# A change to a kernel

A Trainium2 kernel in raw Bass. Each change is traced through the code before it is run; then its result is given, and at the end why.

## The inputs

From the reference program:

~~~python
D_MODEL = 1024
BATCH = 1
SEQ = 512
DEPTH = 1
GRID_W = 64
CTX_LEN = 256
N_MIXERS = 2
N_A_LAYERS = (DEPTH + N_MIXERS - 1) // N_MIXERS
N_B_LAYERS = DEPTH // N_MIXERS
POOL_WINDOWS = (2, 4, 8, 16)
POOL_GROUPS = 4
POOL_GROUP_DIM = D_MODEL // POOL_GROUPS
NA_HEADS = 16
NA_HEAD_DIM = D_MODEL // NA_HEADS
WIN_H = 8
WIN_W = 16
COL_BAND = 2 * WIN_W
D_FF = 2816
CONV_W = 3
ADA_CHUNKS = 6
EPS = 1e-6
NEG_INF = -1e30
DEPTH_2 = 2
CHUNK = 64
Q_BLOCK = 128
N_HEADS = 16
HEAD_DIM = 64
D_ATT = N_HEADS * HEAD_DIM
SSM_GROUP = 16
D_SSM = D_MODEL
N_GROUPS = D_SSM // SSM_GROUP
STATE = 64
_FF_RAW = -(-8 * D_MODEL // 3)
D_FF_2 = -(-_FF_RAW // 256) * 256
N_FOX = (DEPTH_2 + 1) // 2
N_S5 = DEPTH_2 // 2
DT_MIN = 1e-3
DT_MAX = 1e-1
_drawn_inputs = setup_inputs
def setup_inputs(seed=0):
    out = dict(first_inputs(seed))
    for name, value in second_inputs(seed + 1).items():
        if name != "x":
            out[name + "_2"] = value
    return out
def setup_inputs(seed=0):
    import zlib
    import numpy as np
    out = dict(_drawn_inputs(seed))
    spreads = {}
    factors = {'ffn_conv_b': 3.846,
     'fox_q_gain_2': 4.061,
     'fox_k_gain_2': 4.102,
     's5_lam_re_2': 200.0,
     'mix_post_gain_2': 2.757,
     'ffn_post_gain_2': 3.717,
     's5_log_dt_2': 37.28,
     's5_lam_im_2': 34.456,
     's5_b_re_2': 48.048,
     's5_b_im_2': 48.224,
     's5_c_re_2': 48.864,
     's5_c_im_2': 48.12}
    for name, (base, spread) in spreads.items():
        noise = np.random.default_rng([zlib.crc32(name.encode()), seed]).standard_normal(out[name].shape)
        drawn = base * np.exp(spread * noise) if base else spread * noise
        out[name] = jnp.asarray(drawn.astype(out[name].dtype))
    for name, factor in factors.items():
        out[name] = (out[name] * factor).astype(out[name].dtype)
    return out
~~~

## The kernel

This version passes the check below. Parts that the changes do not touch are left out, as marked.

~~~python
from contextlib import ExitStack
import numpy as np
import concourse.bass as bass
from concourse import mybir
P = 128
F32 = mybir.dt.float32
F32R = mybir.dt.float32r
BF16 = mybir.dt.bfloat16
ALU = mybir.AluOpType
ACT = mybir.ActivationFunctionType
D = 1024
T = 512
TB = T // P
KT = D // P
# ... lines 15 to 28 left out
BLK = 8
NBLK = T // BLK
# ... lines 31 to 40 stand in the diff
        "ffn_pre_0", "ffn_pre_1", "ffn_post_0", "ffn_post_1", "s5_d"]
VCOL = {name: KT * i for i, name in enumerate(VECS)}
# ... lines 43 to 64 left out
S_GLU = S_S5I + KT
# ... lines 66 to 70 left out
def landed_table():
    total, table = [0] * RING, []
    for n in range(SLOTS):
        parts = 1
        for first in (S_DN1, S_DN2, S_DN3):
            if first <= n < first + DNS and (n - first) % HALF_DN == SPLIT_PAIR:
                parts = 2
        total[n % RING] += 16 * parts
# ... lines 79 to 85 stand in the diff
TABLE_SLOT = [4 * t for t in range(4)]
class Tally:
    def __init__(self, eng, sem):
        self.eng, self.sem, self.n = eng, sem, 0
    def add(self, ins):
        ins.then_inc(self.sem, 1)
        self.n += 1
    def settle(self):
        self.eng.wait_ge(self.sem, self.n)
def build(nc, dram, out):
    with ExitStack() as ctx:
# ... lines 97 to 104 left out
        def sb(name, shape, dt=F32):
            return at(name, shape, dt, region(int(np.prod(shape)) * (2 if dt == BF16 else 4) // 4))
        def sem(name):
            return ctx.enter_context(nc.semaphore(name))
        xt = sb("xt", [TB, D])
        h_at = region(2 * KT * T)
        hh = at("hh", [KT, T], F32R, h_at)
        hl = at("hl", [KT, T], F32R, h_at + 4 * KT * T)
# ... lines 113 to 153 left out
        NPW = BLK + 1
        pw_re = sb("pw_re", [PAIRS, NPW])
        pw_im = sb("pw_im", [PAIRS, NPW])
        pwn_im = sb("pwn_im", [PAIRS, NPW])
        pwr_re = sb("pwr_re", [PAIRS, BLK])
# ... lines 159 to 165 stand in the diff
        def in_hid(name, shape, dt, col):
            assert col + int(np.prod(shape)) <= HT * 2 * T, name
            return at(name, shape, dt, hid_at + 4 * col)
# ... lines 169 to 187 left out
        s5s = in_hid("s5s", [20, PAIRS], F32, 13 * D)
# ... lines 189 to 218 left out
        QW = NPW * CH
        KPAD = (BLK - 1) * CH
        KW = KPAD + P
# ... lines 222 to 226 left out
        q_tab = in_h("q_tab", [2, 4, QW], F32, 4 * D)
        prod = in_h("prod", [4, QW], F32, 4 * D + 8 * QW)
        prod_b = in_h("prod_b", [PAIRS, CH], F32, 4 * D + 8 * QW)
        btc = in_h("btc", [2, 4, CH], F32, 4 * D + 12 * QW)
# ... lines 231 to 253 stand in the diff
        c_in = sem("c_in")
        rc_zero = sem("rc_zero")
# ... lines 256 to 325 left out
        q_out = sem("q_out")
        w1_out = sem("w1_out")
        k_out = sem("k_out")
# ... lines 329 to 349 left out
        pth_done = sem("pth_done")
        pt_done = sem("pt_done")
# ... lines 352 to 366 stand in the diff
        out_half = sem("out_half")
        ye_done = sem("ye_done")
        yh_done = sem("yh_done")
        y_done = sem("y_done")
        sig_done = sem("sig_done")
# ... lines 372 to 379 left out
        def rows(g):
            return slice(STATE * (g % 2), STATE * (g % 2) + STATE)
        def by_half(g):
            return 4 * (g % 2) + g // 2
# ... lines 384 to 393 left out
        def h_view(h, q, b, half):
            tiles = h[:, 4 * half:4 * half + 4, :]
            if q == 3:
                return tiles.rearrange("p k (s j) -> p k s j", s=BLK)[:, :, :, CH * b:CH * b + CH]
            return tiles[:, :, P * b:P * b + P]
        def t_view(src, q):
# ... lines 400 to 405 stand in the diff
            return y.rearrange("p (s j) -> p s j", s=BLK)
        @block.sync
        def _(sp):
# ... lines 409 to 411 left out
            def load_fm(n, src):
                ring_free(n)
                sp.dma_start(raw[:, n % RING, :], src).then_inc(raw_full[n % RING], 16)
# ... lines 415 to 443 left out
            def load_gains(q):
                if POST[q]:
                    sp.wait_ge(yb_done, 4 * q)
                    sp.dma_start(gpost[:, :], gain_row(POST[q])).then_inc(gain_in, 16)
                if PRE[q]:
                    sp.wait_ge(h_tok, 8 * q)
                    sp.dma_start(gpre[:, :], gain_row(PRE[q])).then_inc(gain_in, 16)
            sp.dma_start(csil[:, :], dram["c"].to_broadcast([P, D])).then_inc(c_in, 16)
# ... lines 452 to 455 left out
            sp.dma_start(rcnt[:, :, PAD:PAD + T], dram["rcnt"].unsqueeze(0).to_broadcast([P, 4, T])).then_inc(rcnt_in, 16)
# ... lines 457 to 465 left out
            for k, name in enumerate(("s5_lam_re", "s5_lam_im")):
                sp.dma_start(s5s[:, k, :], dram[name]).then_inc(s5_small, 16)
            for h in range(2):
                sp.dma_start(s5s[STATE * h:STATE * h + STATE, 2, :],
                             dram["s5_log_dt"][h:h + 1, :].to_broadcast([STATE, PAIRS])).then_inc(s5_small, 16)
            for g in range(8):
                sp.dma_start(d16[0:CH, g, :], dram["vec"][CH * g:CH * g + CH, vcols("s5_d")]).then_inc(s5_small, 16)
# ... lines 473 to 483 left out
            def tables_at(idx, first, t0):
                for t in range(4):
# ... lines 486 to 497 stand in the diff
            def down_loads(first, dn, t0=None):
# ... lines 499 to 508 left out
            for idx in range(1, KT):
                load_pairs(S_V, idx, v_src[2])
                if idx == RING - 1:
                    sp.wait_ge(wf_zero, 1)
                    for c in range(0, P, 2 * HEADS):
                        sp.dma_start(wf_raw[:, :, c:c + HEADS], dram["fox_f"]).then_inc(wf_in, 16)
# ... lines 515 to 525 stand in the diff
                    load_gains(3)
# ... lines 527 to 529 left out
            def w1_load(i):
                if i >= 2:
# ... lines 532 to 548 stand in the diff
            def u_read(i):
                sp.wait_ge(u_out, 16 * (i + 1))
                if i >= 2:
                    sp.wait_ge(st_mm, i - 1)
                sp.dma_start(ub[:, i, :].rearrange("p (g j) -> p g j", g=8),
# ... lines 554 to 562 stand in the diff
                for g in range(8):
                    sp.dma_start(yfm[CH * g:CH * g + CH, i, :].rearrange("c (s j) -> c s j", s=BLK), src[g])\
                      .then_inc(y_in[i % 4], 16)
# ... lines 566 to 598 stand in the diff
                load_pairs(S_S5O, idx, dram["s5_w"][2 * KT:3 * KT])
# ... lines 600 to 610 left out
        def _(act):
            own = Tally(act, act_own)
            def hi(n):
                if n >= SLOTS:
                    return
                act.wait_ge(raw_full[n % RING], RAW_LANDED[n])
                if n < S_UP1:
                    act.wait_ge(pool_ws, n + 1)
                act.activation(w_hi[:, n % RING, :], raw[:, n % RING, :], ACT.Copy).then_inc(hi_done, 1)
# ... lines 620 to 622 left out
            def bc_copy(i, dst, b0):
                act.wait_ge(bc_mm, i + 1)
                for h in range(2):
                    act.activation(dst[:, HALF * h:HALF * h + HALF], bank[b0 + h][:, :], ACT.Copy).then_inc(bc_done, 1)
# ... lines 627 to 633 left out
            def evict_h(q, b):
                for h in range(2):
                    act.wait_ge(t_mm, 8 * q + 2 * b + h + 1)
                    src = bank_a(q, 2 * (b % 2) + h)[:, :]
                    act.activation(h_view(hh, q, b, h), t_view(src, q), ACT.Copy).then_inc(hh_done, 1)
            def boundary(q, first):
                for b in range(TB):
# ... lines 641 to 655 left out
                    if b == 3:
                        hi(first + 1)
                    if b:
# ... lines 659 to 665 stand in the diff
                                           accum_out=ss_x[:, b:b + 1]))
# ... lines 667 to 674 left out
            def out_half(q, b):
                act.wait_ge(t_mm, 8 * q + 2 * b + 1)
                src = bank_a(q, 2 * (b % 2))[:, :]
                act.activation(of[:, 0:4, P * b:P * b + P], src.rearrange("p (k t) -> p k t", k=4), ACT.Copy)\
                   .then_inc(of_act, 1)
            def conv_up(first, f, base):
                for j in range(HT):
# ... lines 682 to 694 left out
                    act.activation(scr[:, 1, :], scr[:, 0, :], ACT.Gelu_apprx_tanh).then_inc(act_done, 1)
# ... lines 696 to 704 left out
            def store_tables(i, b0):
                flat = "p a b -> p (a b)"
# ... lines 707 to 713 stand in the diff
                for t in range(2):
                    act.activation(kt[0:CH, 4 * t:4 * t + 4, KPAD:KW],
# ... lines 716 to 733 left out
            def s5_small_functions(part):
                if part == 1:
                    act.wait_ge(s5_small, 16 * 12)
                    act.activation(s5s[:, 3, :], s5s[:, 2, :], ACT.Exp).then_inc(s5_act, 1)
                if part == 2:
                    act.wait_ge(s5_par, 1)
                    act.activation(s5s[:, 6, :], s5s[:, 4, :], ACT.Exp).then_inc(s5_act, 1)
                if part == 3:
                    act.wait_ge(s5_par, 2)
                    act.activation(s5s[:, 9, :], s5s[:, 7, :], ACT.Sin).then_inc(s5_act, 1)
                    act.activation(s5s[:, 10, :], s5s[:, 8, :], ACT.Sin).then_inc(s5_act, 1)
            def startup():
# ... lines 746 to 755 left out
                act.activation(vec_t[0:ADA_B, :], bank[0][0:ADA_B, 0:P], ACT.Copy).then_inc(vec_done, 1)
# ... lines 757 to 797 left out
            def values_out(f, n):
                act.wait_ge(slot_mm, n + 1)
                for b in range(TB):
                    src = (bank_a(1, b) if f == 0 else bank_b(1, b))[:, :].rearrange("p (j c) -> p j c", j=4)
                    act.activation(vo_hi[:, 4 * f + 1:4 * f + 5, P * b:P * b + P], src, ACT.Copy).then_inc(vv_hi, 1)
            def fox():
# ... lines 804 to 819 left out
                for i in range(-1, KT):
# ... lines 821 to 842 left out
                    if nxt is not None:
# ... lines 844 to 853 left out
                        act.activation(gsig[:, nxt % 2, :], bank[0][:, :], ACT.Sigmoid).then_inc(g_done, 1)
# ... lines 855 to 860 left out
                hi(S_UP2)
                boundary(2, S_UP2)
# ... lines 863 to 906 stand in the diff
                    hi(S_GLU + m + 5)
# ... lines 908 to 923 left out
        def _(dve):
            own = Tally(dve, dve_own)
            def lo(n):
                if n >= SLOTS:
                    return
                dve.wait_ge(hi_done, n + 1)
                dve.tensor_tensor(w_lo[:, n % RING, :], raw[:, n % RING, :], w_hi[:, n % RING, :].bitcast(F32),
                                  ALU.subtract).then_inc(lo_done, 1)
            def tt(out_, a, b, op):
                own.add(dve.tensor_tensor(out_, a, b, op))
                own.settle()
            def ts(out_, a, s1, s2, op0, op1=None):
                own.add(dve.tensor_scalar(out_, a, s1, s2, op0) if op1 is None else
                        dve.tensor_scalar(out_, a, s1, s2, op0, op1))
                own.settle()
# ... lines 939 to 947 left out
            def low_h(q, b):
                for h in range(2):
                    dve.wait_ge(hh_done, 8 * q + 2 * b + h + 1)
                    src = bank_a(q, 2 * (b % 2) + h)[:, :]
                    dve.tensor_tensor(h_view(hl, q, b, h), t_view(src, q), h_view(hh, q, b, h).bitcast(F32),
                                      ALU.subtract).then_inc(hl_done, 1)
            def out_half(q, b):
                dve.wait_ge(t_mm, 8 * q + 2 * b + 2)
                src = bank_a(q, 2 * (b % 2) + 1)[:, :]
# ... lines 957 to 1022 left out
            def diagonal(dst, cols):
                shape = [P, KT, P]
# ... lines 1025 to 1081 left out
            def start_tables(t0):
                dve.wait_ge(slot_mm, S_DN1 if t0 == 0 else S_DN2)
                own.add(dve.memset(kt[0:CH, :, 0:KPAD], 0.0))
                if t0 == 0:
# ... lines 1086 to 1092 stand in the diff
                for part, other, op in ((0, 1, ALU.subtract), (1, 0, ALU.add)):
                    own.add(dve.tensor_tensor(bt[:, part, :, :], zr, b_raw[:, part, :, :], ALU.mult))
# ... lines 1095 to 1117 stand in the diff
                    dve.wait_ge(rt_mm, i)
                    dve.wait_ge(q_out, 16 * i)
# ... lines 1120 to 1127 left out
                dve.sem_inc(r_done, 1)
# ... lines 1129 to 1133 left out
                dve.sem_inc(q_done, 1)
            def skip_taps(i):
                shape = [CH, 2, 4, CH]
# ... lines 1137 to 1226 left out
            def fox():
# ... lines 1228 to 1281 left out
                for idx in range(5, KT):
                    lo(S_FO + idx)
# ... lines 1284 to 1314 stand in the diff
                z = sg[:, m % 2, :]
                own.add(dve.tensor_tensor(by_block(z), by_block(z), by_place(yfm[:, m, :]), ALU.mult))
                own.settle()
                own.add(dve.tensor_copy(z_hi[:, m, :], z))
# ... lines 1319 to 1330 stand in the diff
                for idx in range(5, KT):
                    lo(S_S5O + idx)
# ... lines 1333 to 1335 left out
            def startup():
# ... lines 1337 to 1343 left out
                dve.sem_inc(consts, 1)
# ... lines 1345 to 1363 left out
                dve.tensor_tensor(band_lo[:, :, :, :], band_f[:, :, :, :], band_hi[:, :, :, :].bitcast(F32),
                                  ALU.subtract).then_inc(bandl_done, 1)
# ... lines 1366 to 1414 left out
        def _(pool):
            own = Tally(pool, pool_own)
            def tt(out_, a, b, op):
                own.add(pool.tensor_tensor(out_, a, b, op))
                own.settle()
            def ts(out_, a, s1, s2, op0, op1=None):
                own.add(pool.tensor_scalar(out_, a, s1, s2, op0) if op1 is None else
                        pool.tensor_scalar(out_, a, s1, s2, op0, op1))
                own.settle()
# ... lines 1424 to 1428 left out
            pool.sem_inc(ident_done, 1)
# ... lines 1430 to 1436 left out
            pool.sem_inc(ident_done, 1)
            pool.wait_ge(rcnt_in, 16)
            for v, blk in enumerate((0, 1, 3)):
# ... lines 1440 to 1447 left out
                    own.settle()
# ... lines 1449 to 1454 stand in the diff
                pool.wait_ge(s5_act, 1)
                tt(v(4), lam_re, dt, ALU.mult)
                pool.sem_inc(s5_par, 1)
# ... lines 1458 to 1468 left out
                ts(v(8), v(12), -1.0, float(np.pi / 2), ALU.mult, ALU.add)
                pool.sem_inc(s5_par, 1)
# ... lines 1471 to 1476 stand in the diff
                    n = dst.stop - dst.start
                    m_re = pw_re[:, :, mul:mul + 1].to_broadcast([P, PAIRS, n])
                    m_im = pw_im[:, :, mul:mul + 1].to_broadcast([P, PAIRS, n])
                    t1 = s5t[:, 0, 0:PAIRS * n].rearrange("p (a b) -> p a b", b=n)
                    t2 = s5t[:, 1, 0:PAIRS * n].rearrange("p (a b) -> p a b", b=n)
# ... lines 1482 to 1499 left out
                tt(v(13), v(11), lam_im, ALU.mult)
                tt(v(12), v(12), v(13), ALU.subtract)
# ... lines 1502 to 1507 stand in the diff
        @block.tensor
        def _(pe):
# ... lines 1510 to 1513 left out
            def fm_part(n, dst, rh, rl, k0, k1):
                s = n % RING
                for k in range(k0, k1):
                    mm = passes(dst, w_hi[:, s, P * k:P * k + P], w_lo[:, s, P * k:P * k + P], rh[:, k, :], rl[:, k, :],
                                k == 0, k == KT - 1)
                return mm
            def fm_slot(n, dst, rh, rl):
                pe.wait_ge(lo_done, n + 1)
                fm_part(n, dst, rh, rl, 0, KT).then_inc(slot_mm, 1)
            def tm_part(n, k, b, dst, ah, al, first, last):
# ... lines 1524 to 1526 left out
                cols = slice(P * b, P * b + P)
                return passes(dst, ah[:, cols], al[:, cols], wh, wl, first, last)
            def transpose_block(q, b):
                for h in range(2):
# ... lines 1531 to 1543 left out
                    for k in range(4):
                        cols = slice(P * (4 * h + k), P * (4 * h + k) + P)
                        src = xt[:, b, cols] if q == LAST else htok[:, b % 2, cols]
# ... lines 1547 to 1841 left out
            def states(i):
                p = i % 2
# ... lines 1844 to 1850 stand in the diff
                        mm = pe.matmul(bank[6 + p][rows(g), c:c + NBLK], w1[:, p, t, g // 2, rows(g)],
# ... lines 1852 to 1887 stand in the diff
                first_slot(3, S_S5I, bank[4][:, :])
                for i in range(1, KT):
                    if i >= 2:
                        pe.wait_ge(ut_done, i - 1)
# ... lines 1892 to 1911 stand in the diff
                for m in range(RING, KT):
                    glu_part([m], 0, KT)
                for idx in range(4):
                    n = S_S5O + idx
                    pe.wait_ge(lo_done, n + 1)
                    pe.wait_ge(sig_done, 4)
# ... lines 1918 to 1923 left out
                pe.wait_ge(sig_done, KT)
# ... lines 1925 to 2005 left out
~~~

## The check

Each version is built for the chip and then run in the instruction-level simulator with its race detector on. The run must end, and the outputs must be finite and agree with the reference within bounds. A version can fail by a data race, a semaphore race, a deadlock, NaN or inf, wrong values, a read of memory that it has not written, or a refusal by the build. The simulator fills memory that was never written with NaN and refuses most reads of bytes that still belong to an earlier tile.

## Change 1, to the kernel above

~~~diff
--- before.py
+++ after.py
@@ -31,10 +31,8 @@
 CH = 16
 GROUPS = D // CH
 PAIRS = GROUPS // 2
-HPAIRS = PAIRS // 2
 STATE = 64
-LEVELS = 3
-Q2S = 3
+TABS = 4
 HALF = T
 VECS = ["mix_pre_g", "mix_post_g", "ffn_pre_g", "ffn_post_g", "pool_scale",
         "mix_pre_0", "mix_pre_1", "mix_post_0", "mix_post_1",
@@ -79,7 +77,7 @@
         table.append(total[n % RING])
     return table
 RAW_LANDED = landed_table()
-BANK_B = [0, 0, 4, 4, 4, 4]
+BANK_B = [0, 0, 4, 4, 0, 0]
 POST = [None, None, "mix_post_0", "ffn_post_0", "mix_post_1", "ffn_post_1"]
 PRE = [None, "mix_pre_0", "ffn_pre_0", "mix_pre_1", "ffn_pre_1", None]
 LAST = 5
@@ -159,7 +157,10 @@
         pwr_im = sb("pwr_im", [PAIRS, BLK])
         z_re = sb("z_re", [PAIRS])
         z_im = sb("z_im", [PAIRS])
-        factors = sb("factors", [LEVELS + 1, 3, PAIRS])
+        turn8 = sb("turn8", [2, PAIRS])
+        mag8 = sb("mag8", [PAIRS])
+        turn_new = sb("turn_new", [2, 2, NBLK])
+        turn_t = sb("turn_t", [2, 2, NBLK // 2])
         d16 = sb("d16", [8, KT])
         selcol = sb("selcol", [HEADS])
         junk = sb("junk", [2, HALF], BF16)
@@ -231,23 +232,26 @@
         kt = in_h("kt", [8, KW], F32, 4 * D + 12 * QW + 8 * CH)
         dd = in_h("dd", [8, CH], F32, 4 * D + 12 * QW + 8 * CH + 8 * KW)
         us = in_hid("us", [KT, T], F32, 0)
+        ye = in_hid("ye", [KT, T], F32, 0)
         yfm = in_hid("yfm", [KT, T], F32, 0)
         ub = in_hid("ub", [KT, T], F32, 4 * D)
         z_hi = in_hid("z_hi", [KT, T], F32R, 4 * D)
-        xs = in_hid("xs", [2, 2, HPAIRS, NBLK], F32, 8 * D)
+        xs = in_hid("xs", [4, 2, 4, NBLK], F32, 8 * D)
+        turn = in_hid("turn", [2, 2, 4 * NBLK], F32, 10 * D)
+        t_same = in_hid("t_same", [2, 4 * NBLK], F32, 11 * D)
+        t_cross = in_hid("t_cross", [2, 4 * NBLK], F32, 11 * D + T)
         z_lo = in_hid("z_lo", [KT, T], F32R, 8 * D)
         w1 = in_hid("w1", [2, 2, 4, P], F32, 12 * D)
-        ye = in_hid("ye", [4, T], F32, 12 * D)
-        w3 = in_hid("w3", [2, 8, P], F32, 14 * D)
-        q2 = in_hid("q2", [Q2S, 2, 4, QW], F32, 16 * D)
-        terms = in_hid("terms", [2, 2, HPAIRS, NBLK // 2], F32, 16 * D + Q2S * 8 * QW)
+        w3 = in_hid("w3", [TABS, 8, P], F32, 14 * D)
         sg = in_hid("sg", [2, T], F32, 14 * D)
+        q2 = in_hid("q2", [TABS, 2, 4, P], F32, 18 * D)
         gain_dram = nc.dram_tensor("gain_scratch", (ADA_B, P), F32, kind="Internal").ap()
         w1_dram = nc.dram_tensor("w1_scratch", (KT, P, 8 * P), F32, kind="Internal").ap()
-        k_dram = nc.dram_tensor("k_scratch", (KT, CH, 8, KW), F32, kind="Internal").ap()
+        w3_dram = nc.dram_tensor("w3_scratch", (KT, P, 8, P), F32, kind="Internal").ap()
+        turn_dram = nc.dram_tensor("turn_scratch", (KT, P, 2, 4, NBLK), F32, kind="Internal").ap()
         u_dram = nc.dram_tensor("u_scratch", (KT, P, T), F32, kind="Internal").ap()
         y_dram = nc.dram_tensor("y_scratch", (KT, P, T), F32, kind="Internal").ap()
-        q_dram = nc.dram_tensor("q_scratch", (KT, P, 8 * QW), F32, kind="Internal").ap()
+        q_dram = nc.dram_tensor("q_scratch", (KT, P, 8, P), F32, kind="Internal").ap()
         bank = [ctx.enter_context(nc.psum_tensor(f"bank{i}", [P, T], F32)) for i in range(8)]
         small_in = sem("small_in")
         x_in = sem("x_in")
@@ -352,15 +356,18 @@
         pv_mm = sem("pv_mm")
         o_done = sem("o_done")
         w1_in = [sem("w1_in0"), sem("w1_in1")]
-        w3_in = [sem("w3_in0"), sem("w3_in1")]
-        q2_in = [sem(f"q2_in{p}") for p in range(Q2S)]
+        w3_in = [sem(f"w3_in{p}") for p in range(TABS)]
+        q2_in = [sem(f"q2_in{p}") for p in range(TABS)]
+        turn_in = [sem("turn_in0"), sem("turn_in1")]
+        turn_new_done = sem("turn_new_done")
+        turn_out = sem("turn_out")
+        rotated = sem("rotated")
         ub_in = [sem(f"ub_in{i}") for i in range(2)]
         u_out = sem("u_out")
-        y_out = sem("y_out")
+        y_out = [sem("y_out0"), sem("y_out1")]
         y_in = [sem(f"y_in{i}") for i in range(4)]
         ut_done = sem("ut_done")
         st_mm = sem("st_mm")
-        xs_done = sem("xs_done")
         rec_done = sem("rec_done")
         w3_mm = sem("w3_mm")
         out_mm = sem("out_mm")
@@ -400,6 +407,8 @@
             if q == 3:
                 return src.rearrange("p (k j s) -> p k s j", k=4, s=BLK)
             return src.rearrange("p (k t) -> p k t", k=4)
+        def glu_bank(m):
+            return bank[(m + 4) % 8]
         def by_block(y):
             return y.rearrange("p (j s) -> p s j", s=BLK)
         def by_place(y):
@@ -486,12 +495,15 @@
                     i = t0 + t
                     if idx == TABLE_SLOT[t] + 6:
                         sp.wait_ge(q_done, i + 1)
-                        sp.dma_start(q_dram[i], q_tab[:, :, :, :].rearrange("p a b c -> p (a b c)")).then_inc(q_out, 16)
+                        sp.dma_start(q_dram[i], q_tab[:, :, :, CH:QW].rearrange("p a b c -> p (a b) c")).then_inc(q_out, 16)
                     if idx == TABLE_SLOT[t] + 10:
                         sp.wait_ge(w1_done, 2 * i + 2)
                         sp.dma_start(w1_dram[i], w1_new[:, :, :, :].rearrange("p a b c -> p (a b c)")).then_inc(w1_out, 16)
                         sp.wait_ge(kd_done, i + 1)
-                        sp.dma_start(k_dram[i], kt[0:CH, :, :]).then_inc(k_out, 16)
+                        rows_of = w3_dram[i].rearrange("(c s) g m -> s c g m", s=BLK)
+                        for s in range(BLK):
+                            at_s = KPAD - CH * s
+                            sp.dma_start(rows_of[s], kt[0:CH, :, at_s:at_s + P]).then_inc(k_out, 16)
             def load_s5_matrices():
                 sp.dma_start(b_raw[:, :, :, :], dram["s5_b"]).then_inc(s5_big, 16)
                 sp.dma_start(cc[:, :, :, :], dram["s5_c"]).then_inc(s5_big, 16)
@@ -515,11 +527,19 @@
                         sp.dma_start(bf_col[c:c + HEADS, :], dram["fox_bf"]).then_inc(wf_in, 16)
                 if idx == RING + 1:
                     load_gains(2)
+            def turn_store(n):
+                if n % 2 == 0:
+                    k = n // 2
+                    sp.wait_ge(turn_new_done, k + 1)
+                    sp.dma_start(turn_dram[k // 2][:, :, 2 * (k % 2):2 * (k % 2) + 2, :], turn_new[:, :, :, :])\
+                      .then_inc(turn_out, 16)
             for j in range(KT):
                 for t, part in enumerate((0, 1, 3)):
                     load_fm(S_QKG + 3 * j + t, dram["fox_in"][4 * j + part])
+                    turn_store(3 * j + t)
             for idx in range(KT):
                 load_pairs(S_FO, idx, dram["fox_out"])
+                turn_store(3 * KT + idx)
             for n in range(UPS):
                 load_fm(S_UP2 + n, dram["up2"][n])
                 if n == RING + 1:
@@ -532,17 +552,20 @@
                     sp.wait_ge(st_mm, i - 1)
                 sp.dma_start(w1[:, i % 2, :, :, :].rearrange("p a b c -> p (a b c)"), w1_dram[i])\
                   .then_inc(w1_in[i % 2], 16)
+            def turn_load(i):
+                if i >= 2:
+                    sp.wait_ge(rec_done, i - 1)
+                sp.dma_start(turn[:, i % 2, :, :].rearrange("p t c -> p (t c)"),
+                             turn_dram[i].rearrange("p t r j -> p (t r j)")).then_inc(turn_in[i % 2], 16)
             def w3_load(i):
-                if i >= 2:
-                    sp.wait_ge(w3_mm, i - 1)
-                for s in range(BLK):
-                    sp.dma_start(w3[s::BLK, i % 2, :, :], k_dram[i][:, :, KPAD - CH * s:KPAD - CH * s + P])\
-                      .then_inc(w3_in[i % 2], 16)
+                if i >= TABS:
+                    sp.wait_ge(w3_mm, i - TABS + 1)
+                sp.dma_start(w3[:, i % TABS, :, :], w3_dram[i]).then_inc(w3_in[i % TABS], 16)
             def q2_load(i):
-                if i >= Q2S:
-                    sp.wait_ge(out_mm, i - Q2S + 1)
-                sp.dma_start(q2[:, i % Q2S, :, :, :].rearrange("p a b c -> p (a b c)"), q_dram[i])\
-                  .then_inc(q2_in[i % Q2S], 16)
+                if i >= TABS:
+                    sp.wait_ge(out_mm, i - TABS + 1)
+                sp.dma_start(q2[:, i % TABS, :, :, :].rearrange("p a b c -> p (a b) c"), q_dram[i])\
+                  .then_inc(q2_in[i % TABS], 16)
             def u_write(i):
                 sp.wait_ge(ut_done, i + 1)
                 sp.dma_start(u_dram[i], us[:, i, :]).then_inc(u_out, 16)
@@ -554,9 +577,9 @@
                              u_dram[i].rearrange("(g c) (s j) -> (c s) g j", c=CH, s=BLK)).then_inc(ub_in[i % 2], 16)
             def y_write(i):
                 sp.wait_ge(ye_done, i + 1)
-                sp.dma_start(y_dram[i], ye[:, i % 4, :]).then_inc(y_out, 16)
+                sp.dma_start(y_dram[i], ye[:, i, :]).then_inc(y_out[i % 2], 16)
             def y_read(i):
-                sp.wait_ge(y_out, 16 * (i + 1))
+                sp.wait_ge(y_out[i % 2], 16 * (i // 2 + 1))
                 if i >= 4:
                     sp.wait_ge(yh_done, i - 3)
                 src = y_dram[i].rearrange("(s c) (g j) -> g c s j", c=CH, g=8)
@@ -566,33 +589,46 @@
             for idx in range(1, RING):
                 load_fm(S_S5I + idx, dram["s5_w"][idx])
             sp.wait_ge(slot_mm, S_S5I)
-            sp.wait_ge(k_out, 16 * KT)
+            sp.wait_ge(k_out, 16 * BLK * KT)
+            sp.wait_ge(turn_out, 16 * PAIRS // 2)
             sp.wait_ge(w1_out, 16 * KT)
             sp.wait_ge(q_out, 16 * KT)
             for i in range(2):
                 w1_load(i)
-                w3_load(i)
+                turn_load(i)
             for i in range(KT):
                 load_fm(S_S5I + RING + i, dram["s5_w"][RING + i])
                 u_write(i)
-                if 2 <= i < 6:
+                if i % 2 == 0:
+                    w3_load(i // 2)
+                else:
+                    q2_load(i // 2)
+                u_read(i)
+                if i >= 2:
                     w1_load(i)
-                    w3_load(i)
-                u_read(i)
-                if i == 2:
-                    load_gains(4)
+                    turn_load(i)
                 if i == 5:
-                    w1_load(6)
-                if i in (3, 4, 6):
-                    q2_load((3, 4, 6).index(i))
-            w1_load(7)
+                    y_write(0)
+                    y_write(1)
+                    y_read(0)
+                    y_read(1)
+            w3_load(4)
+            w3_load(5)
+            q2_load(4)
+            y_write(2)
+            y_write(3)
+            y_read(2)
+            y_read(3)
             w3_load(6)
             w3_load(7)
-            for i in range(KT):
+            for i in range(5, KT):
+                q2_load(i)
+            load_gains(4)
+            for i in (4, 6):
                 y_write(i)
-                if i + Q2S < KT:
-                    q2_load(i + Q2S)
+                y_write(i + 1)
                 y_read(i)
+                y_read(i + 1)
             for m in range(RING, KT):
                 load_fm(S_GLU + m, dram["s5_w"][KT + m])
             for idx in range(KT):
@@ -659,7 +695,7 @@
                         if b == 1 and q in (1, 3):
                             act.wait_ge(w1_out, 16 * 4 * (q // 2 + 1))
                             act.wait_ge(q_out, 16 * 4 * (q // 2 + 1))
-                            act.wait_ge(k_out, 16 * 4 * (q // 2 + 1))
+                            act.wait_ge(k_out, 16 * BLK * 4 * (q // 2 + 1))
                         evict_h(q, b - 1)
                     act.wait_ge(x_done, TB * q + b + 1)
                     own.add(act.activation(junk_h[:, :], xt[:, b, :], ACT.Square, scale=1 / 32,
@@ -707,7 +743,7 @@
                 act.wait_ge(rt_mm, i + 1)
                 if i % 4:
                     act.wait_ge(w1_out, 16 * i)
-                    act.wait_ge(k_out, 16 * i)
+                    act.wait_ge(k_out, 16 * BLK * i)
                 for t in range(2):
                     act.activation(w1_new[:, t, :, :].rearrange(flat), bank[b0 + t][:, :], ACT.Copy).then_inc(w1_done, 1)
                 act.wait_ge(k_mm, i + 1)
@@ -863,44 +899,40 @@
             def evict_u(i):
                 act.wait_ge(slot_mm, S_S5I + i + 1)
                 act.activation(us[:, i, :], bank[4 + i % 2][:, :], ACT.Copy).then_inc(ut_done, 1)
-            def evict_states(i):
-                act.wait_ge(st_mm, i + 1)
-                dst = xs[:, i // 4, :, 4 * (i % 4):4 * (i % 4) + 4, :].rearrange("p t r j -> p t (r j)")
-                act.activation(dst, bank[6 + i % 2][:, :].rearrange("p (t c) -> p t c", t=2), ACT.Copy).then_inc(xs_done, 1)
             def gelu(i):
                 act.wait_ge(out_mm, i + 1)
-                if i >= 4:
-                    act.wait_ge(y_out, 16 * (i - 3))
-                act.activation(ye[:, i % 4, :], bank[i][:, :], ACT.Gelu_apprx_tanh).then_inc(ye_done, 1)
+                act.wait_ge(u_out, 16 * (i + 1))
+                act.activation(ye[:, i, :], bank[i % 4][:, :], ACT.Gelu_apprx_tanh).then_inc(ye_done, 1)
             def high_y(i):
                 act.wait_ge(y_in[i % 4], 16 * BLK * (i // 4 + 1))
                 act.activation(hh[:, i, :], yfm[:, i, :], ACT.Copy).then_inc(yh_done, 1)
-            def half_out(i0):
-                gelu(i0)
-                gelu(i0 + 1)
-                high_y(i0)
-                gelu(i0 + 2)
-                high_y(i0 + 1)
-                gelu(i0 + 3)
-                high_y(i0 + 2)
-                high_y(i0 + 3)
             def gate(m):
                 act.wait_ge(slot_mm, S_GLU + m + 1)
                 if m >= 2:
                     act.wait_ge(z_done, m - 1)
-                act.activation(by_block(sg[:, m % 2, :]), by_place(bank[m][:, :]), ACT.Sigmoid).then_inc(sig_done, 1)
+                act.activation(by_block(sg[:, m % 2, :]), by_place(glu_bank(m)[:, :]), ACT.Sigmoid).then_inc(sig_done, 1)
             def s5():
-                for i in range(KT):
+                for i in range(6):
                     hi(S_S5I + i + LEAD)
                     evict_u(i)
-                    if i >= 2:
-                        evict_states(i - 2)
-                evict_states(KT - 2)
+                gelu(0)
+                gelu(1)
+                hi(S_GLU + 1)
+                evict_u(6)
+                hi(S_GLU + 2)
+                evict_u(7)
+                high_y(0)
+                high_y(1)
                 hi(S_GLU + 3)
-                evict_states(KT - 1)
+                gelu(2)
+                gelu(3)
                 hi(S_GLU + 4)
-                half_out(0)
-                half_out(4)
+                high_y(2)
+                high_y(3)
+                for i in range(4, KT):
+                    gelu(i)
+                for i in range(4, KT):
+                    high_y(i)
                 prime(ACT.Sigmoid)
                 for m in range(KT):
                     gate(m)
@@ -1086,7 +1118,6 @@
                     dve.wait_ge(s5_par, 3)
                     own.add(dve.tensor_copy(pwr_re[:, :, :], pw_re[:, :, 0:BLK][:, :, ::-1]))
                     own.add(dve.tensor_copy(pwr_im[:, :, :], pw_im[:, :, 0:BLK][:, :, ::-1]))
-                    scan_factors()
                 dve.wait_ge(s5_big, 32 if t0 == 0 else 64)
                 zr = z_re[:, :].unsqueeze(2).to_broadcast([P, PAIRS, CH])
                 zi = z_im[:, :].unsqueeze(2).to_broadcast([P, PAIRS, CH])
@@ -1095,23 +1126,6 @@
                     own.add(dve.tensor_tensor(prod_b[:, :, :], zi, b_raw[:, other, :, :], ALU.mult))
                     own.settle()
                     tt(bt[:, part, :, :], bt[:, part, :, :], prod_b[:, :, :], op)
-            def scan_factors():
-                def fac(e, part):
-                    return factors[:, e, part, :]
-                own.add(dve.tensor_copy(fac(0, 0), pw_re[:, :, BLK]))
-                own.add(dve.tensor_copy(fac(0, 1), pwn_im[:, :, BLK]))
-                own.add(dve.tensor_copy(fac(0, 2), pw_im[:, :, BLK]))
-                own.settle()
-                for e in range(1, LEVELS + 1):
-                    before = fac(e - 1, 0), fac(e - 1, 2)
-                    own.add(dve.tensor_tensor(fac(e, 0), before[0], before[0], ALU.mult))
-                    own.add(dve.tensor_tensor(fac(e, 1), before[1], before[1], ALU.mult))
-                    own.add(dve.tensor_tensor(fac(e, 2), before[0], before[1], ALU.mult))
-                    own.settle()
-                    tt(fac(e, 0), fac(e, 0), fac(e, 1), ALU.subtract)
-                    own.add(dve.tensor_scalar(fac(e, 1), fac(e, 2), -2.0, None, ALU.mult))
-                    own.settle()
-                    ts(fac(e, 2), fac(e, 2), 2.0, None, ALU.mult)
             def tables(i):
                 if i % 4:
                     dve.wait_ge(k_mm, i)
@@ -1284,31 +1298,36 @@
                 early_half(2)
                 lo(S_UP2)
                 boundary(2, S_UP2)
-            def mac(half, first, step, n, e):
-                def at_blocks(j):
-                    return xs[:, half, :, :, j:j + (n - 1) * step + 1:step]
-                hs = slice(HPAIRS * half, HPAIRS * half + HPAIRS)
-                now, before = at_blocks(first), at_blocks(first - 2 ** e)
-                real, cross = terms[:, 0, :, :, 0:n], terms[:, 1, :, :, 0:n]
-                f0 = factors[:, e, 0, hs].unsqueeze(1).unsqueeze(3).to_broadcast([P, 2, HPAIRS, n])
-                own.add(dve.tensor_tensor(real, f0, before, ALU.mult))
+            def recurrence(i):
+                p, x = i % 2, xs[:, i % 4, :, :, :].rearrange("p t r j -> p t (r j)")
+                b = bank[6 + p][:, :].rearrange("p (t c) -> p t c", t=2)
+                shape = [P, 2, 4 * NBLK]
+                cos = turn[:, p, 0, :].unsqueeze(1).to_broadcast(shape)
+                sin = turn[:, p, 1, :].unsqueeze(1).to_broadcast(shape)
+                same, cross = t_same[:, :, :], t_cross[:, :, :]
+                dve.wait_ge(st_mm, i + 1)
+                dve.wait_ge(turn_in[p], 16 * (i // 2 + 1))
+                own.add(dve.tensor_tensor(same, b, cos, ALU.mult))
+                own.add(dve.tensor_tensor(cross, b[:, ::-1, :], sin, ALU.mult))
+                own.settle()
+                dve.sem_inc(rotated, 1)
+                own.add(dve.tensor_tensor(same[:, 0, :], same[:, 0, :], cross[:, 0, :], ALU.add))
+                own.add(dve.tensor_tensor(same[:, 1, :], same[:, 1, :], cross[:, 1, :], ALU.subtract))
+                own.settle()
                 for t in range(2):
-                    f = factors[:, e, 1 + t, hs].unsqueeze(2).to_broadcast([P, HPAIRS, n])
-                    own.add(dve.tensor_tensor(cross[:, t, :, :], f, before[:, 1 - t, :, :], ALU.mult))
-                own.settle()
-                tt(real, real, cross, ALU.add)
-                tt(now, now, real, ALU.add)
-            def recurrence(half):
-                dve.wait_ge(xs_done, 4 * half + 4)
-                for e in range(LEVELS):
-                    mac(half, 2 ** (e + 1) - 1, 2 ** (e + 1), NBLK >> (e + 1), e)
-                    if half == 0 and e:
-                        lo(S_GLU + e)
-                top_step = 2 ** LEVELS
-                for j in range(2 * top_step - 1, NBLK, top_step):
-                    mac(half, j, top_step, 1, LEVELS)
-                for e in reversed(range(LEVELS)):
-                    mac(half, 3 * 2 ** e - 1, 2 ** (e + 1), (NBLK >> (e + 1)) - 1, e)
+                    for r in range(4):
+                        cols = slice(NBLK * r, NBLK * r + NBLK)
+                        decay = mag8[:, 4 * i + r:4 * i + r + 1].to_broadcast([P, NBLK])
+                        own.add(dve.tensor_tensor_scan(cross[:, t, cols], decay, same[:, t, cols], 0.0, ALU.mult, ALU.add))
+                own.settle()
+                if i >= 4:
+                    dve.wait_ge(out_mm, i - 3)
+                own.add(dve.tensor_tensor(same, cross, cos, ALU.mult))
+                own.add(dve.tensor_tensor(x, cross[:, ::-1, :], sin, ALU.mult))
+                own.settle()
+                own.add(dve.tensor_tensor(x[:, 0, :], same[:, 0, :], x[:, 0, :], ALU.subtract))
+                own.add(dve.tensor_tensor(x[:, 1, :], same[:, 1, :], x[:, 1, :], ALU.add))
+                own.settle()
                 dve.sem_inc(rec_done, 1)
             def gate(m):
                 dve.wait_ge(sig_done, m + 1)
@@ -1319,12 +1338,14 @@
                 own.settle()
                 dve.tensor_tensor(z_lo[:, m, :], z, z_hi[:, m, :].bitcast(F32), ALU.subtract).then_inc(z_done, 1)
             def s5():
-                for i in range(6):
+                for i in range(KT):
                     lo(S_S5I + i + LEAD)
-                recurrence(0)
+                    if i >= 2:
+                        recurrence(i - 2)
                 lo(S_GLU + 3)
-                recurrence(1)
+                recurrence(KT - 2)
                 lo(S_GLU + 4)
+                recurrence(KT - 1)
                 for m in range(KT):
                     gate(m)
                     lo(S_GLU + m + 5)
@@ -1449,6 +1470,50 @@
                 inner = band_f[:, v, :, PAD:PAD + P]
                 tt(inner, inner, ident[:, :].unsqueeze(1).to_broadcast([P, 4, P]), ALU.subtract)
             pool.sem_inc(band_done, 1)
+            def unit_turn():
+                v = lambda k: s5s[:, k, :]
+                tt(mag8[:, :], v(6), v(6), ALU.mult)
+                tt(v(11), v(10), v(10), ALU.mult)
+                tt(v(12), v(9), v(9), ALU.mult)
+                tt(v(13), v(10), v(9), ALU.mult)
+                for e in range(3):
+                    if e:
+                        tt(mag8[:, :], mag8[:, :], mag8[:, :], ALU.mult)
+                        tt(v(11), turn8[:, 0, :], turn8[:, 0, :], ALU.mult)
+                        tt(v(12), turn8[:, 1, :], turn8[:, 1, :], ALU.mult)
+                        tt(v(13), turn8[:, 0, :], turn8[:, 1, :], ALU.mult)
+                    tt(turn8[:, 0, :], v(11), v(12), ALU.subtract)
+                    ts(turn8[:, 1, :], v(13), 2.0, None, ALU.mult)
+                tt(v(11), turn8[:, 0, :], turn8[:, 0, :], ALU.mult)
+                tt(v(12), turn8[:, 1, :], turn8[:, 1, :], ALU.mult)
+                tt(v(11), v(11), v(12), ALU.add)
+                ts(v(11), v(11), -0.5, 1.5, ALU.mult, ALU.add)
+                for t in range(2):
+                    tt(turn8[:, t, :], turn8[:, t, :], v(11), ALU.mult)
+            def turn_tables(k):
+                pairs = slice(2 * k, 2 * k + 2)
+                re, im = turn_new[:, 0, :, :], turn_new[:, 1, :, :]
+                if k:
+                    pool.wait_ge(turn_out, 16 * k)
+                own.add(pool.memset(re[:, :, 0:1], 1.0))
+                own.add(pool.memset(im[:, :, 0:1], 0.0))
+                own.add(pool.tensor_copy(re[:, :, 1], turn8[:, 0, pairs]))
+                own.add(pool.tensor_copy(im[:, :, 1], turn8[:, 1, pairs]))
+                own.settle()
+                for e in range(6):
+                    n = 2 ** e
+                    last = min(2 * n + 1, NBLK)
+                    src, dst, w = slice(1, last - n), slice(n + 1, last), last - n - 1
+                    m_re = re[:, :, n:n + 1].to_broadcast([P, 2, w])
+                    m_im = im[:, :, n:n + 1].to_broadcast([P, 2, w])
+                    t1, t2 = turn_t[:, 0, :, 0:w], turn_t[:, 1, :, 0:w]
+                    own.add(pool.tensor_tensor(t1, re[:, :, src], m_re, ALU.mult))
+                    tt(t2, im[:, :, src], m_im, ALU.mult)
+                    tt(re[:, :, dst], t1, t2, ALU.subtract)
+                    own.add(pool.tensor_tensor(t1, re[:, :, src], m_im, ALU.mult))
+                    tt(t2, im[:, :, src], m_re, ALU.mult)
+                    tt(im[:, :, dst], t1, t2, ALU.add)
+                pool.sem_inc(turn_new_done, 1)
             def s5_parameters():
                 v = lambda k: s5s[:, k, :]
                 lam_re, lam_im, dt = v(0), v(1), v(3)
@@ -1471,6 +1536,7 @@
                 pool.wait_ge(s5_act, 4)
                 own.add(pool.memset(pw_re[:, :, 0:1], 1.0))
                 own.add(pool.memset(pw_im[:, :, 0:1], 0.0))
+                unit_turn()
                 tt(pw_re[:, :, 1], v(6), v(10), ALU.mult)
                 tt(pw_im[:, :, 1], v(6), v(9), ALU.mult)
                 def power(dst, src, mul):
@@ -1502,6 +1568,8 @@
                 tt(z_im[:, :], v(12), v(14), ALU.mult)
                 pool.sem_inc(s5_par, 1)
             s5_parameters()
+            for k in range(PAIRS // 2):
+                turn_tables(k)
             for i in range(KT):
                 pool.wait_ge(yh_done, i + 1)
                 pool.tensor_tensor(hl[:, i, :], yfm[:, i, :], hh[:, i, :].bitcast(F32), ALU.subtract).then_inc(y_done, 1)
@@ -1844,7 +1912,7 @@
                 pe.wait_ge(ub_in[i % 2], 16 * (i // 2 + 1))
                 pe.wait_ge(w1_in[p], 16 * (i // 2 + 1))
                 if i >= 2:
-                    pe.wait_ge(xs_done, i - 1)
+                    pe.wait_ge(rotated, i - 1)
                 for g in range(8):
                     for t in range(2):
                         c = 4 * NBLK * t + NBLK * (g // 2)
@@ -1852,36 +1920,42 @@
                                        ub[:, i, NBLK * g:NBLK * g + NBLK], start=True, stop=True)
                 mm.then_inc(st_mm, 1)
             def inside(i):
-                p = i % 2
-                pe.wait_ge(w3_in[p], 16 * BLK * (i // 2 + 1))
-                if i in (4, 5):
-                    pe.wait_ge(ut_done, i + 3)
-                if i >= 6:
-                    pe.wait_ge(xs_done, i + 1)
+                p = i % TABS
+                pe.wait_ge(w3_in[p], 16 * (i // TABS + 1))
+                if i >= 4:
+                    pe.wait_ge(ye_done, i - 3)
                 for g in range(8):
-                    mm = pe.matmul(bank[i][:, NBLK * g:NBLK * g + NBLK], w3[:, p, by_half(g), :],
+                    mm = pe.matmul(bank[i % 4][:, NBLK * g:NBLK * g + NBLK], w3[:, p, by_half(g), :],
                                    ub[:, i, NBLK * g:NBLK * g + NBLK], start=g == 0, stop=False, skip_group_check=True)
                 mm.then_inc(w3_mm, 1)
-            def across(i):
-                p = i % Q2S
-                pe.wait_ge(rec_done, i // 4 + 1)
-                pe.wait_ge(q2_in[p], 16 * (i // Q2S + 1))
-                for h in range(2):
-                    for g in range(h, 8, 2):
+            def across_one(i, g, t):
+                return pe.matmul(bank[i % 4][:, NBLK * g + 1:NBLK * g + NBLK], q2[rows(g), i % TABS, t, g // 2, :],
+                                 xs[rows(g), i % 4, t, g // 2, 0:NBLK - 1],
+                                 start=False, stop=g >= 6 and t == 1, skip_group_check=True)
+            def across_two(i):
+                for j in (i, i + 1):
+                    pe.wait_ge(q2_in[j % TABS], 16 * (j // TABS + 1))
+                pe.wait_ge(rec_done, i + 2)
+                for swap in range(2):
+                    for r4 in range(4):
                         for t in range(2):
-                            mm = pe.matmul(bank[i][:, NBLK * g + 1:NBLK * g + NBLK], q2[rows(g), p, t, g // 2, CH:QW],
-                                           xs[rows(g), i // 4, t, 4 * (i % 4) + g // 2, 0:NBLK - 1],
-                                           start=False, stop=g == 7 and t == 1, skip_group_check=True)
+                            across_one(i + swap, 2 * r4, t)
+                            mm = across_one(i + 1 - swap, 2 * r4 + 1, t)
                     mm.then_inc(out_half, 1)
-                    pe.wait_ge(out_half, 2 * i + h + 1)
-                pe.sem_inc(out_mm, 1)
+                    pe.wait_ge(out_half, i + swap + 1)
+                pe.sem_inc(out_mm, 2)
             def glu_part(ms, k0, k1):
                 pe.wait_ge(y_done, k1)
                 for m in ms:
                     if k0 == 0:
                         pe.wait_ge(lo_done, S_GLU + m + 1)
-                        pe.wait_ge(ye_done, m + 1)
-                    mm = fm_part(S_GLU + m, bank[m][:, :], hh, hl, k0, k1)
+                        if m < 2:
+                            pe.wait_ge(ut_done, 7 + m)
+                        elif m < 4:
+                            pe.wait_ge(rotated, 5 + m)
+                        else:
+                            pe.wait_ge(ye_done, m + 1)
+                    mm = fm_part(S_GLU + m, glu_bank(m)[:, :], hh, hl, k0, k1)
                     if k1 == KT:
                         mm.then_inc(slot_mm, 1)
             def s5():
@@ -1892,20 +1966,23 @@
                     fm_slot(S_S5I + i, bank[4 + i % 2][:, :], hh, hl)
                     if i >= 2:
                         states(i - 2)
-                        if i < 6:
-                            inside(i - 2)
-                states(KT - 2)
+                    if i in (4, 6):
+                        inside(i - 4)
+                        inside(i - 3)
+                    if i in (5, 7):
+                        across_two(i - 5)
+                states(6)
+                glu_part([0, 1], 0, 2)
+                states(7)
                 inside(4)
                 inside(5)
-                states(KT - 1)
+                glu_part([2], 0, 2)
+                glu_part([0, 1, 2], 2, 4)
                 inside(6)
                 inside(7)
-                for i in range(4):
-                    across(i)
-                glu_part(range(4), 0, 2)
-                glu_part(range(4), 2, 4)
-                for i in range(4, KT):
-                    across(i)
+                across_two(4)
+                glu_part([3], 0, 4)
+                across_two(6)
                 glu_part(range(4), 4, 6)
                 glu_part([4], 0, 6)
                 glu_part(range(RING), 6, KT)
~~~

### Trace

1. Hunks in order.
 - Constants: `TABS = 4` replaces `HPAIRS`, `LEVELS`, `Q2S`. `BANK_B` entries 4 and 5 go from 4 to 0.
 - SBUF: `factors` out; `turn8`, `mag8`, `turn_new`, `turn_t` in. In the hid region: `ye`, `xs`, `turn`, `t_same`, `t_cross`, `w3`, `q2`.
 - DRAM: `w3_dram`, `turn_dram`; `q_dram` narrower; `k_dram` out.
 - Semaphores: `turn_in`, `turn_new_done`, `turn_out`, `rotated`, a split `y_out`, longer `w3_in` and `q2_in`; `xs_done` out.
 - `glu_bank`; sync stores and load order; three `k_out` waits; ACT order; DVE `recurrence` as a rotated scan; Pool `unit_turn` and `turn_tables`; PE `states`, `inside`, `across_two`, `glu_part` and their order.

2. Space. The hid bound is `HT * 2 * T` = 22·1024 = 22D with 22 tiles of D_FF. `xs` is 2048 words at 8D–10D, `turn` 1024 at 10D–11D, `t_same` and `t_cross` 512 each up to 12D, `w1` 12D–14D, `w3` 4096 at 14D–18D, `q2` 4096 at 18D–22D. The last ends exactly at the bound and the assert uses `<=`. Outside hid, 384 words leave and 64+32+256+128 = 480 arrive, a growth of 384 bytes per partition; the total cannot be formed.

3. Table stores. `CH:QW` is 16:144, 128 columns, matching `q_dram`. For `w3_dram`, row c·8+s receives `kt[c, :, 112-16s : 240-16s]`, the same mapping as the old `w3[s::BLK]`. `k_out` now rises 128 per table; the printed waits use `16 * BLK * i`, and table i+1 is stored only after `kd_done` i+2, which follows ACT's wait. No later increment can fill an earlier count.

4. `unit_turn`. With v(6) magnitude, v(9) sine, v(10) cosine, the passes give powers 2, 4, 8 for both `mag8` and `turn8`, then one normalising step. Does scratch v(11)–v(13) destroy live values? `tt(v(13), v(11), lam_im...)` comes after `pw_re[:, :, 1]` is made; lines 1482 to 1499 are left out, but the z formula needs a−1, available only after the call. `s5_act` 4 covers v(6), v(9), v(10). Each step settles.

5. `turn_tables`. e=0: n=1, last=3, column 2. e=4: columns 17–32. e=5: last=64, w=31, columns 33–63. All 64 are written; w ≤ 32 fits `turn_t`. `turn_t` is rewritten only after a settle. Pool waits `turn_out` 16k before overwriting. `turn_store` is called for n=0..31, so 16 stores for k=0..15, and the final wait `16 * PAIRS // 2` = 256 agrees. Pairs 2k, 2k+1 land in tile k//2, rows 2(k%2). Store 0 waits only on Pool, whose parameters the DVE's first tables already need.

6. Recurrence arithmetic. `same` = (re·cos + im·sin, im·cos − re·sin), a turn by −jθ. The scan is state = mag8·state + same; the turn back gives re·cos − im·sin and im·cos + re·sin. This is the inclusive recurrence. Column 4i+r of `mag8` matches row r of `turn_dram[i]`. Each product takes one PSUM input at most, so the skill's PSUM limit on VectorE is kept. The scan overwrites `cross` after `own.settle()`. `xs[i%4]` is rewritten after `out_mm` i−3, so across for i−4 is over (i=4: needs 1, has 2).

7. PSUM banks. Inputs use 4 and 5, states 6 and 7, outputs `i % 4`. `inside(4)` waits `ye_done` 1, gelu(0) off bank 0. `glu_bank` gives 4,5,6,7,0,1,2,3. m=0 waits `ut_done` 7 (input 6, bank 4); m=1 waits 8 (input 7, bank 5). m=2 waits `rotated` 7, recurrence 6 on bank 6; m=3 waits 8. m=4 waits `ye_done` 5, gelu(4) on bank 0. `states(i)` waits `rotated` i−1, two tiles back. All exact.

8. Could two row tiles write one bank together in `across_two`? At swap 0, bank i takes even g (rows 0–63) and bank i+1 odd g (rows 64–127); at swap 1 they exchange, after the `out_half` wait. The skill says matmuls complete in program order, so the final increment covers its partner. Counts i+1, i+2 for i=0,2,4,6 end at 8.

 Stop now appears at g=6 and again at g=7. `skip_group_check=True` is set, and the PSUM page says `last_mm` has no hardware effect. Only `inside` at g=0 sets start, so no partial sum is cleared.

9. Liveness through the middle trip. RING is 5 from the glu calls, and LEAD of 3 fits the `hi` sequence. PE at i=4 needs `w3` 0 and 1, loaded at sync i=0 and 2. PE i=5 `across_two(0)` needs `q2` 0,1 (sync i=1,3) and `rec_done` 2. Sync i=5 then waits `ye_done` 1: ACT reaches gelu(0) after evict_u(5), and `out_mm` comes from PE i=5.

 Suspicion: PE i=6 `inside(3)` wants `w3_load(3)`, at sync i=6 behind `u_write(6)`. That needs evict_u(6), which needs the slot matmul earlier in PE i=6 and, ahead of it on ACT, gelu(0) and gelu(1), whose `out_mm` comes from PE i=5, and `hi(S_GLU + 1)`, loaded at sync i=4. No cycle. PE i=7 wants `q2_load(3)`, behind `u_write(7)`, freed likewise by slot 7.

10. Tail. `glu_part([0, 1], 0, 2)` needs `y_done` 2: high_y(0), (1) follow evict_u(7), which also proves `hh` and `hl` were fully read. `turn_load(7)` needs `rec_done` 6, met by states(5). `y_done` 4 needs `y_read` 2 and 3, which follow `across_two(2)`. `inside(6)` needs `ye_done` 3. `across_two(6)` needs `rec_done` 8; recurrence 7 needs `out_mm` 4 and states(7), both earlier on PE.

11. Aliases. `ye[i]` overlays `us[i]`: gelu waits `u_out` 16(i+1), and u_read(i) on the sync queue keeps only one u store in flight. `yfm[i]` overlays `ye[i]`: y_read(i) waits `y_out[i % 2]`. Values 16, 32, 48, 64 are met with one store per parity in flight, which heeds the DMA page's warning on shared semaphores. `sg` over `w3` slot 0 and `z_hi`/`z_lo` over `ub`/`xs`/`turn` are written after complete gate matmuls, behind every across on PE. The `w3_in`, `q2_in` and `turn_in` refills each follow a consumer's increment.

12. `BANK_B[4] = 0`. PE waits `sig_done` 4 before the first S5O slots and `sig_done` KT later. With gates 0–3 in banks 4–7, the first half must move to 4–7 and the second to 0–3, which the swap does if `bank_a` and `bank_b` are complementary. Their definitions, and the bank bases of the third feed-forward, are left out.

13. Weighing. No printed access lacks an order. The riskiest is `across_two` with paired row tiles, closed by `pe.wait_ge(out_half, i + swap + 1)`; next is `ye` over `us`, closed by the `u_out` wait in `gelu`. What remains is unseen use of the swapped banks. A pass is expected.

Verdict before the run: it passes the check (chance of passing: 77 in 100).

### Result

The version passed the check. It also gave the right result on a Trainium2 chip.

## Why change 1 passed

A near version failed with a semaphore race:

~~~text
SemaphoreRace: SP (I-835) waits for semaphore $227 y_out >= 16, which can be met by SP (I-831) (incremented it to 16) and also by SP (I-833) (incremented it to 32): on hardware the wait may pass after either.
~~~

From that version to this one:

~~~diff
--- before.py
+++ after.py
@@ -365,5 +365,5 @@
         ub_in = [sem(f"ub_in{i}") for i in range(2)]
         u_out = sem("u_out")
-        y_out = sem("y_out")
+        y_out = [sem("y_out0"), sem("y_out1")]
         y_in = [sem(f"y_in{i}") for i in range(4)]
         ut_done = sem("ut_done")
@@ -578,7 +578,7 @@
             def y_write(i):
                 sp.wait_ge(ye_done, i + 1)
-                sp.dma_start(y_dram[i], ye[:, i, :]).then_inc(y_out, 16)
+                sp.dma_start(y_dram[i], ye[:, i, :]).then_inc(y_out[i % 2], 16)
             def y_read(i):
-                sp.wait_ge(y_out, 16 * (i + 1))
+                sp.wait_ge(y_out[i % 2], 16 * (i // 2 + 1))
                 if i >= 4:
                     sp.wait_ge(yh_done, i - 3)
@@ -921,7 +921,7 @@
                 evict_u(6)
                 hi(S_GLU + 2)
+                evict_u(7)
                 high_y(0)
                 high_y(1)
-                evict_u(7)
                 hi(S_GLU + 3)
                 gelu(2)
~~~

The easiest place to break was the new paired traffic. `y_write(0)` and `y_write(1)` are now issued before `y_read(0)`, so two stores are in flight at once.

With `y_out = sem("y_out")`, `sp.wait_ge(y_out, 16 * (i + 1))` could be met by either store. The message says this: SP I-835 waits for 16, which I-831 (to 16) and I-833 (to 32) can both meet. They are likely the first pair; the message does not give the tiles. The deciding rule stands in the message and on the Trainium skill's DMA page, which wants one semaphore per in-flight slot, because partial completions of two DMAs can fill one count.

`then_inc(y_out[i % 2], 16)` with `sp.wait_ge(y_out[i % 2], 16 * (i // 2 + 1))` separates the pair. On each parity the next store follows that parity's earlier read on the sync queue: `y_read(0)` before `y_write(2)`, `y_read(4)` before `y_write(6)`. The kernel before the change also used one semaphore, but issued `y_write(i)` and `y_read(i)` in turn, so only one store was in flight.

The diff's other edit, which moves `evict_u(7)` ahead of `high_y(0)`, does not touch these counts; its effect alone is not run.

The trace in hindsight. The forecast was right. Step 11 decided it: with a semaphore for each parity, "one store per parity in flight" means one store per semaphore, where the near version had the same two stores in flight on one semaphore. The trace ranked `across_two` first and did not name the shared count as the nearest break.

The recount gives 480 words in for 384 out, 16 turn stores totalling 256, `k_out` rising 128 per table, and 48 on each wait of `y_read(4)` and `y_read(5)`.

Step 12 rested on left-out lines: the definitions of `bank_a` and `bank_b`. Step 2's tile count, step 4's lines after `power` and step 9's `RING` and `LEAD` were inferred. The pass in the simulator settles step 12's doubt for the checker, and the right result on the chip supports it there.

To carry over. When a change batches DMA stores that used to alternate with their reads, count how many stores are in flight per semaphore at each wait. A wait for the first store's count needs a semaphore that the second store does not raise, unless the second store's increment is ordered after that wait or after the first store's increment.
